# A change to a kernel

A Trainium2 kernel in raw Bass. Each change is traced through the code before it is run; then its result is given, and at the end why.

## The inputs

From the reference program:

~~~python
D_MODEL = 1024
BATCH = 1
SEQ = 1024
DEPTH = 2
N_META = 16
HEAD_DIM = 128
HA = 4
HB = 4
DA = HA * HEAD_DIM
DB = HB * HEAD_DIM
CONV_WIDTH = 4
CHUNK = 64
Q_BLOCK = 128
W_IN_COLS = 4 * DA + 2 * HA + 3 * DB
SSM_WIDTH = D_MODEL
GROUP = 16
N_GROUPS = SSM_WIDTH // GROUP
STATE = 64
D_FF = int(math.ceil(8 * D_MODEL / 3 / 256)) * 256
N_EVEN = (DEPTH + 1) // 2
N_ODD = DEPTH // 2
EPS = 1e-6
kernel_name = "hybrid_deltanet_stickbreak_s5_trunk"
~~~

The reference program's inputs, by name, type and shape:

~~~text
x: float32 [1, 1024, 1024]
meta_tokens: float32 [16, 1024]
norm_mix_pre: float32 [2, 1024]
norm_mix_post: float32 [2, 1024]
norm_ffn_pre: float32 [2, 1024]
norm_ffn_post: float32 [2, 1024]
ffn_w_gate: float32 [2, 1024, 2816]
ffn_w_up: float32 [2, 1024, 2816]
ffn_w_down: float32 [2, 2816, 1024]
hyb_w_in: float32 [1, 1024, 3592]
hyb_conv_w: float32 [1, 4, 1536]
dn_a_log: float32 [1, 4]
dn_dt_bias: float32 [1, 4]
dn_out_norm: float32 [1, 128]
hyb_w_out: float32 [1, 1024, 1024]
ssm_w_in: float32 [1, 1024, 1024]
ssm_lambda_re: float32 [1, 64, 64]
ssm_lambda_im: float32 [1, 64, 64]
ssm_log_step: float32 [1, 64]
ssm_b_re: float32 [1, 64, 64, 16]
ssm_b_im: float32 [1, 64, 64, 16]
ssm_c_re: float32 [1, 64, 16, 64]
ssm_c_im: float32 [1, 64, 16, 64]
ssm_d: float32 [1, 1024]
ssm_w_glu: float32 [1, 1024, 2048]
~~~

## The kernel

This version passes the check below. Parts that the changes do not touch are left out, as marked.

~~~python
from contextlib import ExitStack
import numpy as np
import concourse.bass as bass
from concourse import mybir
F32 = mybir.dt.float32
F32R = mybir.dt.float32r
I32 = mybir.dt.int32
ALU = mybir.AluOpType
ACT = mybir.ActivationFunctionType
P = 128
N_META, SEQ, D = 16, 1024, 1024
T = N_META + SEQ
KT = D // P
HEADS = 4
HD = 128
# ... lines 16 to 25 left out
DQ, DK, DV, DZ, SQ, SK, SV = 0, 4, 8, 12, 16, 20, 24
# ... lines 27 to 32 left out
G_CH, STATE, CH = 16, 64, 8
N_GROUPS = D // G_CH
S_PAIRS = N_GROUPS // 2
# ... lines 36 to 39 left out
GPT = 8
# ... lines 41 to 61 left out
S_LRE, S_LIM, S_LOG, S_BRE, S_BIM, S_CRE, S_CIM, S_D = 0, 32, 64, 96, 608, 1120, 1632, 2144
N_S5 = S_D + N_GROUPS
S5_EARLY_AT = 11100
TOEPLITZ_LAG = PAIRS - KT
B_BC, B_PHB, B_PHA, B_PR, B_MAG8, B_D = 0, 256, 384, 456, 528, 532
# ... lines 67 to 69 left out
N_SET_A, N_SET, N_SET_ALL = 2696, 3720, A_TOEPLITZ + GPT * P
# ... lines 71 to 181 left out
def s5_tables(carve, at):
    p = Places(carve, at)
    p.put("par", N_S5)
# ... lines 185 to 194 left out
def s5_build_views(carve, at):
# ... lines 196 to 202 left out
    p.put("dd", GPT, G_CH)
# ... lines 204 to 210 left out
def s5_views(carve):
    p = Places(carve, 0)
    p.put("y", GPT, NY)
# ... lines 214 to 229 left out
    for s in range(2):
        at = 4 * T + N_SET_A * s
        w = 4 * T + 2 * N_SET_A + (N_SET_ALL - N_SET_A) * s
        z["sets"].append({
# ... lines 234 to 236 left out
            "t": carve(w + 2 * QP * P, GPT, P)})
# ... lines 238 to 249 left out
def trunk(nc, xT, wstream, small_in, const_in, s5_in, outT):
    with ExitStack() as ctx:
# ... lines 252 to 258 left out
        s5_y = nc.dram_tensor("s5_y", (KT, P, GPT * NY), F32, kind="Internal").ap()
        s5_tab = nc.dram_tensor("s5_tab", (P, KT + 1, N_TAB), F32, kind="Internal").ap()
        s5_set = nc.dram_tensor("s5_set", (KT, P, N_SET_ALL), F32, kind="Internal").ap()
        s5_k = nc.dram_tensor("s5_k", (G_CH, KT, GPT, LAGS * G_CH), F32, kind="Internal").ap()
# ... lines 263 to 280 left out
        area = sb("area", [P, AREA])
# ... lines 282 to 349 left out
        s5 = {k: sem("s5_" + k) for k in (
            "params", "act", "angles", "tables", "tab_stored", "t_stored",
# ... lines 352 to 357 left out
        s5_u_in = [x[:, i, :].bitcast(F32).rearrange("p (g j) -> p g j", g=GPT) for x in (act_hi, act_lo) for i in range(2)]
# ... lines 359 to 381 left out
        dve_chain_sem = sem("dve_chain")
# ... lines 383 to 398 left out
        def _(sp):
# ... lines 400 to 408 left out
            def load_u(m):
# ... lines 410 to 416 left out
                sp.dma_start(s5_u_in[m % U_BUFS].rearrange("p g j -> p (g j)"),
                             s5_u[m].rearrange("t (c g) j -> (t c) (g j)", g=GPT)).then_inc(s5[f"u_loaded{m % U_BUFS}"], 16)
            def load_y(m):
                sp.wait_ge(s5["y_stored"], 16 * (m + 2))
                sp.wait_ge(s5["gelu"], m + 1)
                sp.dma_start(z["yh"].rearrange("p (r j) -> p r j", r=CH),
                             s5_y[m].rearrange("(r c) (g j) -> (c g) r j", r=CH, g=GPT)
                             ).then_inc(s5["y_loaded"], 16)
            def copy_toeplitz(m):
                sp.wait_ge(s5["k_stored"], (m + 2) * (16 * CH))
                for t in range(CH):
                    sp.dma_start(s5_set[m][t * G_CH:t * G_CH + G_CH, A_TOEPLITZ:N_SET_ALL].rearrange("c (g w) -> c g w", g=GPT),
# ... lines 429 to 462 left out
            def by_channel(name, slab):
                return slab.rearrange("(g c) w -> c g w", g=GPT) if name[0:3] == "glu" else slab
# ... lines 465 to 512 left out
        def _(pool):
# ... lines 514 to 516 left out
            def split(name, slots, i, before):
                for j, slot in enumerate(slots):
# ... lines 519 to 530 left out
                    if name == "ssm_in":
                        per_block = lambda w: w.rearrange("p (k c g) -> p k c g", c=G_CH, g=GPT)
                        src = stage[:, h, :].rearrange("p (k g c) -> p k c g", c=G_CH, g=GPT)
                        ones_block = ones.rearrange("p (a c g) -> p a c g", a=1, c=G_CH).to_broadcast([P, KT, G_CH, GPT])
# ... lines 535 to 565 left out
        def _(pe):
# ... lines 567 to 975 left out
                for j in range(i + 1):
                    w = min(P, nk - j * P)
                    last = mm(bank[6 + g % 2][:, 0:nq], sv["vt"][hd % 2][0:w, j * P:j * P + P],
                              sv["wt"][g % 2][0:w, j, 0:nq], start=(j == 0), stop=(j == i))
                last.then_inc(sk["o"], 1)
            pe.wait_ge(group_free, 6 + GATE_GROUPS + len(CUTS) * N_PROJ)
            sb_values(0)
            sb_scores(0)
            sb_scores(1)
            for g in range(HEADS * BLOCKS):
                sb_turn(g)
                if g + 2 < HEADS * BLOCKS:
                    sb_scores(g + 2)
                sb_out(g)
                if g % BLOCKS == V_AT and g // BLOCKS < HEADS - 1:
                    sb_values(g // BLOCKS + 1)
            pe.wait_ge(dn["out"], 2)
            pe.wait_ge(sk["o_lo"], HEADS * BLOCKS)
            tile_groups("w_out_a", 0, GROUPS_BEFORE["w_out_a"])
            g0 = GROUPS_BEFORE["w_out_b"]
            cut_groups("w_out_b", 0, g0, 0, range(6))
            for c in (1, 2):
                cut_groups("w_out_b", 0, g0, c, (0, 1))
                norm_sum(1, c - 1, 0)
                cut_groups("w_out_b", 0, g0, c, (2, 3, 4))
                norm_sum(1, c - 1, 1)
                cut_groups("w_out_b", 0, g0, c, (5,))
            ffn(0, 1)
            def ssm_piece(i, c, tiles=range(4)):
                for j in tiles:
                    pe.wait_ge(split_done, split_value("ssm_in", i, j))
                    g = GROUPS_BEFORE["ssm_in"] + 12 * i + 4 * c + j
                    pe.wait_ge(group_free, g + 1)
                    if (i, j) == (0, 0):
                        halved_gemm(bank[4 * c % 6], 0, CUTS[c], 6 + c).then_inc(group_done, 1)
                        continue
                    for k in range(KT):
                        last = gemm(bank[(4 * c + j) % 6], j, k, k, CUTS[c], k == 0, k == KT - 1)
                    last.then_inc(group_done, 1)
            def ssm_late(hs):
                for h in hs:
                    j, c = divmod(h, 3)
                    if c == 0:
                        pe.wait_ge(split_done, split_value("ssm_in", 1, j))
                    if h > 1:
                        pe.wait_ge(group_free, 6 + GROUPS_BEFORE["ssm_in"] + 12 + h - 1)
                    for k in range(KT):
                        last = gemm(bank[6 + h % 2], j, k, k, CUTS[c], k == 0, k == KT - 1)
                    last.then_inc(group_done, 1)
            ssm_piece(0, 0, (0, 1))
            norm_sum(2, 1, 1)
# ... lines 1027 to 1035 stand in the diff
                win = z["win"][m % 4]
                pe.wait_ge(s5[f"win_loaded{m % 4}"], 16 * (m // 4 + 1))
                pe.wait_ge(s5[f"u_loaded{m % U_BUFS}"], (m // U_BUFS + 1) * 16)
                pe.wait_ge(s5["v_read"], m + 1)
                for part in range(2):
                    for q in range(QP):
                        for b in range(2):
                            r = slice(STATE * b, STATE * b + STATE)
                            o = bank[q][r, part * NJ:part * NJ + NJ]
                            last = mm(o, win[part][:, q, r], s5_u_in[m % U_BUFS][:, 2 * q + b, :], start=True, stop=True)
                last.then_inc(s5["v"], 1)
            def s5_outputs(m):
                s, turn = m % 2, m // 2
                w = z["sets"][s]
                half = [slice(STATE * b, STATE * b + STATE) for b in range(2)]
                pe.wait_ge(s5[f"b_loaded{s}"], (turn + 1) * 16)
                pe.wait_ge(s5["y_sb"], m + 1)
                js = slice(FIRST_Y, NJ)
                for q in range(QP):
                    o = [bank[4 + b][:, q * NY:q * NY + NY] for b in range(2)]
                    for b in range(2):
                        mm(o[b], w["t"][:, 2 * q + b, :], s5_u_in[m % U_BUFS][:, 2 * q + b, js], start=True, stop=False)
                    if q == 0:
                        pe.wait_ge(s5["x"], m + 1)
                    for b in range(2):
                        mm(o[b], w["wout"][0][half[b], q, :], z["x"][0][half[b], q, js], start=False, stop=False)
                    for b in range(2):
                        last = mm(o[b], w["wout"][1][half[b], q, :], z["x"][1][half[b], q, js], start=False, stop=True)
                last.then_inc(s5["y"], 1)
            def glu_steps(items, ks):
                for t in items:
                    for v in range(2):
                        j = 2 * (t // 3) + v
                        if ks.start == 0:
                            pe.wait_ge(split_done, split_value("glu_a", 0, j))
                        for k in ks:
                            pe.wait_ge(s5["lo"], k + 1)
                            last = gemm(glu_bank(t, v), slots_of("glu_a")[1][j], k, k, LATE_CUTS[t % 3], k == 0, k == KT - 1)
                        if ks.stop == KT:
                            last.then_inc(group_done, 1)
            ssm_late((0,))
            pe.wait_ge(group_free, 6 + GROUPS_BEFORE["ssm_in"] + 12)
            s5_states(0)
            ssm_late((1, 2))
            s5_states(1)
            ssm_late((3, 4))
            s5_outputs(0)
            s5_states(2)
            ssm_late((5, 6))
            s5_outputs(1)
            s5_states(3)
# ... lines 1087 to 1122 left out
        def _(act):
# ... lines 1124 to 1128 left out
            def norm_load(r, c):
                a, n = cuts_of(r)[c]
                if r == 4 and c == 2:
                    act.wait_ge(nm_stored[0], 16 * 7)
                elif r == 0:
                    pass
                elif c == 2:
                    act.wait_ge(x_ready, 2 * (3 * r + 1))
                elif r > 0:
                    act.wait_ge(x_ready, 2 * (3 * (r - 1) + (3 if c == 0 else 2)))
                act.dma_start(nv["h"][c % 2][:, :, 0:n], stream_in[r][:, :, a:a + n]).then_inc(nm_loaded[c % 2], 16)
# ... lines 1140 to 1157 left out
            def norm_root(r, c, m):
# ... lines 1159 to 1165 left out
                A(rs, rs, ACT.Exp, scale=-0.5).then_inc(nm_root, 1)
# ... lines 1167 to 1174 left out
            def norm_high(r, c):
                a, n = cuts_of(r)[c]
                h = first_h[c] if r == 0 else nv["h"][c % 2]
                for half in range(2):
                    ks = slice(4 * half, 4 * half + 4)
                    act.wait_ge(nm_normed, 2 * (3 * r + c) + half + 1)
                    A(x_hi[:, ks, a:a + n], h[:, ks, 0:n], ACT.Copy).then_inc(nm_high, 1)
            norm_load(0, 0)
# ... lines 1183 to 1188 left out
                act.sem_inc(u_stored[i], 16)
            norm_square(0, 0, 1)
            norm_square(0, 1, 1)
            norm_root(0, 0, 1)
            norm_square(0, 2, 1)
            norm_root(0, 1, 1)
            norm_high(0, 0)
            norm_high(0, 1)
            norm_root(0, 2, 1)
            norm_high(0, 2)
            early = s5_tables(carve, S5_EARLY_AT)
            act.wait_ge(x_ready, 6)
            act.dma_start(early["par"], s5_in).then_inc(s5["params"], 16)
            rows = carve(0, T_ROWS)
            ga, gb = carve(T_ROWS, T_ROWS), carve(2 * T_ROWS, T_ROWS)
            nc.scalar.preload_act_table_set("natural_log_exp_and_others")
            act.wait_ge(nm_normed, 6)
            ch(A(gate_col[0:4, :], small[0:4, A_LOG:A_LOG + 1], ACT.Exp))
            act.wait_ge(gate_dve, 1)
            for c, (a, n) in enumerate(CUTS):
                act.wait_ge(group_done, (1, 2, 5)[c])
                at = FRONT + a
                A(rows[32:36, at:at + n], bank[3 + c][32:36, 0:n], ACT.Exp, scale=-1.0)
                A(ga[0:4, at:at + n], bank[3 + c][0:4, 0:n], ACT.Identity, bias=small[0:4, DT_BIAS:DT_BIAS + 1]
                  ).then_inc(group_free, 1)
            cb, ct, po = conv_views(carve)
            def proj_store(u, s):
                act.dma_start(proj[u][:, FRONT:T_ROWS], po[s % 2]).then_inc(proj_stored[s % 2], 16)
            def conv_tiles(i):
                for s in range(4):
                    u = 4 * i + s
                    par = s % 2
                    act.wait_ge(conv_done, u + 1)
                    for c, (a, n) in enumerate(CUTS):
                        act.wait_ge(group_done, GATE_GROUPS + 3 * u + c + 1)
                        A(cb[par][:, 3 + a:3 + a + n], bank[(3 * s + c) % 6][:, 0:n], ACT.Copy).then_inc(group_free, 1)
                    act.wait_ge(conv_done, u + 3)
                    act.wait_ge(proj_stored[par], (2 * i + s // 2 + 1) * 16)
                    A(po[par], ct[par], ACT.Silu).then_inc(proj_out, 1)
                    act.wait_ge(proj_out, u + 3)
                    proj_store(u, s)
            def plain_tiles(tiles, func, scale=1.0):
                for u in tiles:
                    i, s = divmod(u, 4)
                    par = s % 2
                    act.wait_ge(proj_stored[par], (2 * i + s // 2 + 1) * 16)
                    for c, (a, n) in enumerate(CUTS):
                        act.wait_ge(group_done, GATE_GROUPS + 3 * u + c + 1)
                        last = A(po[par][:, a:a + n], bank[(3 * s + c) % 6][:, 0:n], func, scale=scale)
                        last.then_inc(group_free, 1)
                    act.wait_ge(group_free, 6 + GATE_GROUPS + 3 * u + 3)
# ... lines 1240 to 1245 stand in the diff
            ch(A(gb[0:4, tokens], ga[0:4, tokens], ACT.Abs))
            ch.sync()
# ... lines 1248 to 1253 stand in the diff
                              zeros.rearrange("p (a t) -> p a t", a=1).to_broadcast([P, 4, FRONT])
                              ).then_inc(zeros_written, 16)
            no_lag = (LAGS - CH) * G_CH
# ... lines 1257 to 1286 stand in the diff
            store_turns(0, turn_tables)
            plain_tiles((SQ + 2,), ACT.Copy, HD ** -0.5)
            store_turns(1, turn_tables)
            plain_tiles((SQ + 3,), ACT.Copy, HD ** -0.5)
            v = dn_views(carve)
            b_p, b_up, b_t, b_s0, b_s1, b_x, b_y, b_z = (
                bank[0], up_bank[:, 0:HEADS * HB], up_bank[:, HEADS * HB:2 * HEADS * HB], *bank[3:8])
            nc.scalar.preload_act_table_set("natural_log_exp_and_others")
            for i in range(2):
                act.wait_ge(proj_stored[i], 16 * (1 + FIRST_FILLED // 2))
            act.wait_ge(s5["tab_stored"], 16 * 13)
            act.wait_ge(zeros_written, 16 * 11)
            def dn_load(n):
                w = v[n % 2]
                if n > 1:
                    act.wait_ge(dn["qk_raw"], n - 1)
                    act.wait_ge(dn["qd"], n - 1)
                for m, x in ((DK, "k"), (DQ, "q"), (DV, "v")):
                    act.dma_start(h4(w[x]), proj[m:m + 4, :, n * P:n * P + P].rearrange("m p t -> p m t")
                                  ).then_inc(dn[f"qkv_loaded{n % 2}"], 16)
            def dn_load_z(n):
                if n > 1:
                    act.wait_ge(dn["o_gated"], n - 1)
                act.dma_start(h4(v[n % 2]["z"]), proj[DZ:DZ + 4, :, n * P:n * P + P].rearrange("m p t -> p m t")
                              ).then_inc(dn[f"z_loaded{n % 2}"], 16)
            def filled_evac(group):
                tile, c = divmod(group, len(CUTS))
                a, n = CUTS[c]
                u = FIRST_FILLED + tile
                g = GATE_GROUPS + 3 * u + c
                if c == 0 and tile > 1:
                    act.wait_ge(proj_stored[u % 2], 16 * (1 + u // 2))
                act.wait_ge(group_done, g + 1)
                A(filled_out[u % 2][:, a:a + n], (bank[c] if tile == 0 else fill_bank)[:, 0:n], ACT.Copy
                  ).then_inc(group_free, 1)
                if c == len(CUTS) - 1:
                    act.wait_ge(group_free, 6 + g + 1)
                    act.dma_start(proj[u][:, FRONT:T_ROWS], filled_out[u % 2]).then_inc(proj_stored[u % 2], 16)
            def filled_evac_at(n, lev):
                if n and lev in (1, 4):
                    filled_evac(len(CUTS) + 2 + 2 * (n - 1) + lev // 4)
            act.wait_ge(gate_dve, GATE_DVE)
            for n in range(2):
                dn_load(n)
            act.wait_ge(cols_done, 1)
            A(v["cols"][:, 0:8, :], bank[6].rearrange("p (a b) -> p a b", b=64)[:, :, 0:HEADS], ACT.Copy)
            A(v["cols"][:, 8, :], bank[7][:, 0:HEADS], ACT.Copy).then_inc(cols_ready, 1)
            for n in range(2):
                dn_load_z(n)
            def dn_square(n, x, r, used):
                act.wait_ge(dn[f"qkv_loaded{n % 2}"], 48 * (n // 2 + 1))
                act.wait_ge(dn[used], n)
                A(v[r], v[n % 2][x], ACT.Square).then_inc(dn["squares"], 1)
            def dn_square_k(n):
# ... lines 1341 to 1346 left out
            def dn_exp_k(n):
                ch.sync()
                A(v["rk"], v["rk"], ACT.Exp, scale=-0.5).then_inc(dn["rk"], 1)
            def dn_ln_q(n):
                act.wait_ge(dn["sums"], 2 * n + 2)
                ch(A(v["rq"], b_x, ACT.Ln, scale=float(HD), bias=sb_eps[:, 1:2]))
            def dn_exp_q(n):
                ch.sync()
                A(v["rq"], v["rq"], ACT.Exp, scale=-0.5).then_inc(dn["rq"], 1)
            def dn_decay(n):
                w = v[n % 2]
                act.wait_ge(dn["expo"], n + 1)
                A(w["lt"], w["lt"], ACT.Exp).then_inc(dn["decay"], 1)
                A(w["ecol"], w["ecol"], ACT.Exp).then_inc(dn["ecol"], 1)
            def dn_eg(n):
                act.wait_ge(dn["expo"], n + 1)
                A(v[n % 2]["eg"], b_y, ACT.Exp).then_inc(dn["eg"], 1)
            def dn_vt(n):
# ... lines 1365 to 1367 left out
                A(v[n % 2]["vt"], b_z, ACT.Copy).then_inc(dn["vt"], 1)
            def dn_p_sb(n, lev):
                act.wait_ge(dn["p"], level_event(n, lev) + 1)
                r = half_rows[1] if lev == LEVELS - 1 else slice(0, P)
                A(v[n % 2]["p"][r], blocks2(b_p)[r], ACT.Copy).then_inc(dn["p_sb"], 1)
                filled_evac_at(n, lev)
            def dn_vn_sb(n):
                act.wait_ge(dn["vn"], n + 1)
                A(v[n % 2]["t2"], b_s1, ACT.Copy).then_inc(dn["vn_sb"], 1)
            def dn_o_scale(n):
# ... lines 1378 to 1384 left out
                ch(A(w["ss"], w["ss"], ACT.Ln, scale=1.0 / HD, bias=eps_col))
                ch.sync()
                A(w["ss"], w["ss"], ACT.Exp, scale=-0.5).then_inc(dn["o_scale"], 1)
            def dn_high(half):
                A(x_hi[:, 2 * half:2 * half + 2, :], dn_result[half], ACT.Copy).then_inc(dn["o_hi"], 1)
# ... lines 1390 to 1449 left out
            def load_head(hd):
                for m, x in ((SV, "v"), (SQ, "q"), (SK, "k")):
# ... lines 1452 to 1465 left out
            def sb_value_evac(hd):
                for n, j0 in enumerate(range(0, BLOCKS, 4)):
                    act.wait_ge(sk["w_t"], value_group(hd) + n + 1)
                    r, w = (slice(0, P), 4 * P) if n < 2 else (slice(0, TAIL), P)
                    A(sv["vt"][hd % 2][r, j0 * P:j0 * P + w], bank[4 + (value_group(hd) + n) % 2][r, 0:w], ACT.Copy
# ... lines 1471 to 1482 left out
            def sb_evac(g):
# ... lines 1484 to 1487 left out
                for n, j0 in enumerate(range(0, i + 1, 4)):
# ... lines 1489 to 1492 left out
                    A(sv["wt"][g % 2][k, j0:j0 + nj, 0:nq],
                      bank[4 + t % 2][k, 0:nj * P].rearrange("p (j q) -> p j q", j=nj)[:, :, 0:nq], ACT.Copy
                      ).then_inc(sk["wt_sb"], 1)
            def sb_high(g):
                q0, nq, _ = query_block(g % BLOCKS)
                act.wait_ge(sk["o"], g + 1)
                A(x_hi[:, HEADS + g // BLOCKS, q0:q0 + nq], bank[6 + g % 2][:, 0:nq], ACT.Copy).then_inc(sk["o_hi"], 1)
# ... lines 1500 to 1515 left out
            norm_load(1, 0)
            norm_load(1, 1)
            def w_out_a():
                for s in range(2):
                    for c, (a, n) in enumerate(CUTS):
                        act.wait_ge(group_done, GROUPS_BEFORE["w_out_a"] + 3 * s + c + 1)
                        A(acc[:, s, a:a + n], bank[3 * s + c][:, 0:n], ACT.Copy).then_inc(group_free, 1)
            def w_out_b(c, js):
                a, n = CUTS[c]
                for j in js:
                    act.wait_ge(group_done, GROUPS_BEFORE["w_out_b"] + 6 * c + j + 1)
                    A(acc[:, 2 + j, a:a + n], bank[j][:, 0:n], ACT.Copy).then_inc(group_free, 1)
# ... lines 1528 to 1541 left out
            norm_load(1, 2)
# ... lines 1543 to 1552 left out
            def ffn(layer, r):
                base = layer * PAIRS
                gate, f = ffn_views(carve)
                def step(i, st, first=False):
# ... lines 1557 to 1560 left out
                    A(gate[st % 2][:, 0:n], bank[2 * (st % 2)][:, 0:n], ACT.Silu).then_inc(silu_done, 1)
# ... lines 1562 to 1564 left out
                    A(act_hi[:, st % 2, a:a + n], f[st % 2][:, 0:n], ACT.Copy).then_inc(act_high, 1)
# ... lines 1566 to 1569 left out
                def build_win(m, part):
# ... lines 1571 to 1573 left out
                    A(zb["win"][part].rearrange("p q s -> p (q s)"), bank[7], ACT.Copy).then_inc(s5["win"], 1)
                def store_build(m):
# ... lines 1576 to 1578 left out
                    for t in range(CH):
                        act.dma_start(s5_k[:, m, :, t * G_CH:t * G_CH + G_CH],
                                      zb["k"][t * G_CH:t * G_CH + G_CH].rearrange("p (g c) -> p g c", g=GPT)
# ... lines 1582 to 1590 left out
                for st in (3, 4, 5):
                    step(0, st, True)
                if layer == 0:
                    act.sem_inc(s5["win"], 1)
                    act.sem_inc(s5["set_stored"], 16)
                    act.sem_inc(s5["k_stored"], 16 * CH)
                    act.wait_ge(x_ready, 2 * (3 * r + 3))
                    load_tab(0)
                    with act.Fori(1, end - 1) as i:
                        for st in range(6):
                            step(i, st)
                            if st in (2, 3):
                                build_win(i - 1, st - 2)
                        store_build(i - 1)
                        load_tab(i)
                    for st in range(3):
                        step(end - 1, st)
                    act.wait_ge(s5["set_stored"], 16 * KT + 16)
                    act.wait_ge(s5["k_stored"], 16 * CH * (KT + 1))
                    act.wait_ge(s5["tab_loaded"], 16 * KT + 16)
                    norm_load(r + 1, 0)
                    norm_load(r + 1, 1)
                    for st in range(3, 6):
                        step(end - 1, st)
                else:
                    norm_load(r + 1, 0)
                    norm_load(r + 1, 1)
                    with act.Fori(1, end) as i:
                        for st in range(6):
                            step(i, st)
                for st in (0, 1, 2):
                    step(end, st)
                norm_square(r + 1, 0, 0)
                step(end, 3)
                norm_root(r + 1, 0, 0)
                step(end, 4)
                if r + 1 == 4:
                    norm_store(4, 0)
                    norm_square(4, 1, 0)
                    norm_load(4, 2)
                    step(end, 5)
                    norm_root(4, 1, 0)
                    norm_square(4, 2, 0)
                    norm_root(4, 2, 0)
                    norm_store(4, 1)
                    norm_store(4, 2)
                    return
                norm_square(r + 1, 0, 1)
                norm_store(r + 1, 0)
                norm_root(r + 1, 0, 1)
                norm_square(r + 1, 1, 0)
# ... lines 1642 to 1648 stand in the diff
            ffn(0, 1)
            z = s5_views(carve)
            def ssm_evac(i, c, js):
                a, n = CUTS[c]
                for j in js:
                    g = GROUPS_BEFORE["ssm_in"] + 4 * c + j
                    ut = acc[:, j, a:a + n].rearrange("p (s j) -> p s j", s=CH)
                    act.wait_ge(nm_resid, 2 * (3 + c + 1))
                    act.wait_ge(group_done, g + 1)
                    A(ut.rearrange("p s j -> p j s"), bank[(4 * c + j) % 6][:, 0:n].rearrange("p (j s) -> p j s", s=CH),
                      ACT.Copy).then_inc(group_free, 1)
                    act.wait_ge(group_free, 6 + g + 1)
                    act.dma_start(s5_u[j][:, :, a // CH:(a + n) // CH].rearrange("s c j -> c s j"), ut
                                  ).then_inc(u_stored[j], 16)
            def ssm_late_evac(hs):
                for h in hs:
                    j, c = divmod(h, 3)
                    a, n = CUTS[c]
                    g = GROUPS_BEFORE["ssm_in"] + 12 + h
                    ut = spare_slots[0][:, h % 3 * CW:h % 3 * CW + n].rearrange("p (s j) -> p s j", s=CH)
                    if h > 2:
                        act.wait_ge(u_moved[h % 3], 16 * (h // 3))
                    act.wait_ge(group_done, g + 1)
                    A(ut.rearrange("p s j -> p j s"), bank[6 + h % 2][:, 0:n].rearrange("p (j s) -> p j s", s=CH),
                      ACT.Copy).then_inc(group_free, 1)
                    act.wait_ge(group_free, 6 + g + 1)
# ... lines 1675 to 1693 stand in the diff
            gelu_out = [z["yg"], spare_slots[1][:, 0:SEQ]]
            def s5_out(m):
                act.wait_ge(s5["y"], m + 1)
                act.wait_ge(s5["y_stored"], m * 16 + 16)
                A(z["y"].rearrange("p (q b) j -> p b q j", b=2), psum[:, 4:6, :].rearrange("p b (q j) -> p b q j", q=QP),
                  ACT.Copy).then_inc(s5["y_sb"], 1)
                act.wait_ge(s5["y_sb"], m + 2)
                act.dma_start(s5_y[m], z["y"].rearrange("p g j -> p (g j)")).then_inc(s5["y_stored"], 16)
            def s5_gelu(m):
                act.wait_ge(s5["y_loaded"], (m + 1) * 16)
                if m > 1:
                    act.wait_ge(s5["lo"], m - 1)
                A(gelu_out[m % 2].rearrange("p (j s) -> p s j", s=CH),
                  z["yh"].rearrange("p (r j) -> p r j", r=CH)[:, ::-1, :], ACT.Gelu_apprx_tanh).then_inc(s5["gelu"], 1)
            def s5_high(m):
                act.wait_ge(s5["gelu"], m + 2)
                A(x_hi[:, m, N_META:T], gelu_out[m % 2], ACT.Copy).then_inc(s5["hi"], 1)
            ssm_late_evac(range(0, 5))
            for i in range(4):
                act.wait_ge(u_stored[i], 16 * 4)
            s5_out(0)
            ssm_late_evac(range(5, 7))
            s5_out(1)
            ssm_late_evac(range(7, 9))
            s5_gelu(0)
            s5_out(2)
            ssm_late_evac(range(9, 12))
            s5_out(3)
            s5_high(0)
            s5_gelu(1)
            s5_high(1)
            s5_gelu(2)
            s5_high(2)
            for m in range(4, KT):
                s5_out(m)
                s5_gelu(m - 1)
                s5_high(m - 1)
            s5_gelu(KT - 1)
            s5_high(KT - 1)
            gate, _f = ffn_views(carve)
            act.wait_ge(s5["lo"], KT)
            norm_load(3, 0)
            norm_load(3, 1)
            def glu_sigmoid(items):
                for t in items:
                    n = LATE_CUTS[t % 3 if t < 15 else (t - 15) // 3][1]
                    act.wait_ge(group_done, GROUPS_BEFORE["glu_a"] + 2 * t + 2)
                    act.wait_ge(glu_mul, t + 2)
                    A(gate[t % 2][:, 0:n], glu_bank(t, 1)[:, 0:n], ACT.Sigmoid).then_inc(glu_gate, 1)
            glu_sigmoid(range(18))
            norm_square(3, 0, 0)
# ... lines 1745 to 1754 left out
            norm_load(3, 2)
# ... lines 1756 to 1767 left out
        def _(dve):
# ... lines 1769 to 1799 left out
            def norm_low(r, c):
                a, n = cuts_of(r)[c]
                h = first_h[c] if r == 0 else nv["h"][c % 2]
                for half in range(2):
                    ks = slice(4 * half, 4 * half + 4)
                    dve.wait_ge(nm_high, 2 * (3 * r + c) + half + 1)
                    V.tensor_tensor(x_lo[:, ks, a:a + n], h[:, ks, 0:n], x_hi[:, ks, a:a + n].bitcast(F32), sub
                                    ).then_inc(x_ready, 1)
            V.memset(sb_eps[:, 0:1], EPS).then_inc(eps_ready, 1)
            V.memset(sb_eps[:, 1:2], EPS * HD).then_inc(eps_ready, 1)
# ... lines 1810 to 1822 left out
            norm_low(0, 0)
            norm_low(0, 1)
            norm_pre(0, 2)
            norm_low(0, 2)
# ... lines 1827 to 1834 left out
            with dve.Fori(0, 3) as i:
                ch.enter(i, 0, 12)
                for s in range(4):
                    u, par = 4 * i + s, s % 2
                    dve.wait_ge(group_free, 6 + GATE_GROUPS + 3 * u + 3)
                    dve.wait_ge(proj_out, u + 1)
                    ch(V.tensor_scalar(ct[par], cb[par][:, 3:3 + T], small[:, bass.ds(W_CONV + 4 * u + 3, 1)], None, mul))
                    for j in (2, 1, 0):
                        ch.sync()
                        ins = V.scalar_tensor_tensor(out=ct[par], in0=cb[par][:, j:j + T],
                                                     scalar=small[:, bass.ds(W_CONV + 4 * u + j, 1)], in1=ct[par],
# ... lines 1846 to 1872 left out
            def s5_early():
                z = s5_tables(carve, S5_EARLY_AT)
                par = z["par"]
                lre, lim = par[:, S_LRE:S_LRE + 32], par[:, S_LIM:S_LIM + 32]
# ... lines 1877 to 1910 left out
                b3 = lambda at: par[:, at:at + 512].rearrange("p (q c) -> p q c", c=G_CH)
                bre, bim = b3(S_BRE), b3(S_BIM)
# ... lines 1913 to 1957 left out
                dve.sem_inc(s5["tables"], 1)
# ... lines 1959 to 2191 left out
            for c in range(2):
                norm_post(1, c)
                norm_pre(1, c)
                norm_low(1, c)
            def ffn(layer, r):
# ... lines 2197 to 2218 left out
                step(0, 2)
                norm_pre(r, 2)
                norm_low(r, 2)
                for st in (3, 4, 5):
                    step(0, st)
                for c in range(3):
                    add_down(0, c, True)
                if layer == 0:
                    for x in zb["cc"]:
                        ch(V.memset(x, 0.0))
                    ch.sync()
                    with dve.Fori(1, end - 1) as i:
                        ch.enter(i, 1, BUILD_MARKS)
                        for st in range(6):
                            step(i, st)
                            if st == 0:
                                build_in(i - 1)
                            if st == 1:
                                build_out(i - 1)
                            if st == 2:
                                build_phases(i - 1)
                            if st == 5:
                                build_k(i - 1)
                        for c in range(3):
                            add_down(i, c)
                    ch.leave(end - 2)
                else:
                    with dve.Fori(1, end - 1) as i:
                        for st in range(6):
                            step(i, st)
                        for c in range(3):
                            add_down(i, c)
                for st in range(6):
                    step(end - 1, st)
                add_down(end - 1, 0)
                add_down(end - 1, 1)
                step(end, 0)
                step(end, 1)
                add_down(end - 1, 2)
                step(end, 2)
                add_down(end, 0)
                step(end, 3)
                norm_post(r + 1, 0)
                step(end, 4)
                add_down(end, 1)
                if r + 1 == 4:
                    step(end, 5)
                    add_down(end, 2)
                    norm_post(4, 1)
                    norm_post(4, 2)
# ... lines 2269 to 2277 stand in the diff
                                  for i in range(4))
            powers = [tab[:, B_PR + 36 * i:B_PR + 36 * i + 36].rearrange("p (q s) -> p q s", s=CH + 1) for i in range(2)]
            w4 = [P, QP, CH, G_CH]
            a_in, a_out = ([x[:, :, o:o + CH].rearrange("p q (s c) -> p q s c", c=1).to_broadcast(w4) for x in powers]
                           for o in (1, 0))
            over_steps = lambda x: x.rearrange("p q (s c) -> p q s c", s=1).to_broadcast(w4)
            v4 = lambda x: x.rearrange("p q (s c) -> p q s c", s=CH)
            t512 = [x[:, 0:QP * P].rearrange("p (q s c) -> p q s c", q=QP, s=CH) for x in zb["tmp"]]
            w9 = [P, QP, 9, 16]
            t576 = [x.rearrange("p (q a b) -> p q a b", q=QP, b=16) for x in zb["tmp"]]
            by_a = [tab[:, B_PHA + 36 * i:B_PHA + 36 * i + 36].rearrange("p (q a o) -> p q a o", q=QP, o=1).to_broadcast(w9)
                    for i in range(2)]
            by_b = [tab[:, B_PHB + 64 * i:B_PHB + 64 * i + 64].rearrange("p (q o b) -> p q o b", q=QP, o=1).to_broadcast(w9)
                    for i in range(2)]
            halves = [slice(STATE * b, STATE * b + STATE) for b in range(2)]
            def build_in(m):
                dve.wait_ge(s5["tab_loaded"], 16 * (m + 1))
                cmul(v4(zb["m"][0]), v4(zb["m"][1]), a_in[0], a_in[1], over_steps(bre), over_steps(bim), t512[0], t512[1])
                for b, r in enumerate(halves):
                    ch(V.tensor_copy(zb["cc"][0][r, :, b, :], cre[r]))
                    ch(V.tensor_scalar(zb["cc"][1][r, :, b, :], cim[r], -1.0, None, mul))
                ch.sync()
                dve.sem_inc(s5["m"], 1)
            def build_out(m):
                dve.wait_ge(s5["set_stored"], 16 * m + 16)
                cmul(v4(zb["wout"][0]), v4(zb["wout"][1]), a_out[0], a_out[1], over_steps(cre), over_steps(cim),
                     t512[0], t512[1])
                ch(V.tensor_scalar(zb["wout"][1], zb["wout"][1], -1.0, None, mul))
            def build_phases(m):
                o4 = lambda x: x.rearrange("p q (a b) -> p q a b", b=16)
                cmul(o4(zb["ph"][0]), o4(zb["ph"][1]), by_a[0], by_a[1], by_b[0], by_b[1], t576[0], t576[1])
                ch(V.tensor_copy(zb["m8"], tab[:, B_MAG8:B_MAG8 + QP].rearrange("p (q o) -> p q o", o=1)
                                 .to_broadcast([P, QP, NJ])))
                d3 = tab[:, B_D:B_D + GPT].rearrange("p (g c) -> p g c", c=1).to_broadcast([P, GPT, G_CH])
                lag0 = ident[:, P - G_CH:P].rearrange("p (g c) -> p g c", g=1).to_broadcast([P, GPT, G_CH])
                tt(zb["dd"], d3, lag0, mul)
                ch.sync()
                ch(V.memset(zb["m8"][:, :, 0:1], 0.0))
            def build_k(m):
                dve.wait_ge(s5["k"], m + 1)
                dve.wait_ge(s5["k_stored"], (m + 1) * (16 * CH))
                ch(V.tensor_tensor(zb["k"], bank[7][:, 0:P], zb["dd"].rearrange("p g c -> p (g c)"), add))
                ch.sync()
# ... lines 2321 to 2328 stand in the diff
            for part in range(2):
                ch(V.memset(z["x"][part][:, :, 0:1], 0.0))
            ch.sync()
            def s5_scan(m):
                w, rot = z["sets"][m % 2], z["rot"]
                f_re, f_im = (x[:, :, 0:NJ] for x in w["ph"])
                v = psum[:, 0:QP, 0:2 * NJ].rearrange("p q (c j) -> p q c j", c=2)
                turned, summed = z["rot_pairs"]
                by_pair = lambda x: x.rearrange("p c q j -> p q c j")
                flat = lambda x: x.rearrange("p q j -> p (q j)")
                flat2 = lambda x: x.rearrange("p c q j -> p (c q j)")
                dve.wait_ge(s5[f"a_loaded{m % 2}"], 16 * (m // 2 + 1))
                dve.wait_ge(s5["v"], m + 1)
                tt(by_pair(turned), f_re.rearrange("p q (c j) -> p q c j", c=1).to_broadcast([P, QP, 2, NJ]), v, mul)
                tt(rot[2], f_im, v[:, :, 1, :], mul)
                ch(V.scalar_tensor_tensor(out=rot[3], in0=f_im, scalar=-1.0, in1=v[:, :, 0, :], op0=mul, op1=mul))
                ch.sync()
                dve.sem_inc(s5["v_read"], 1)
                tt(flat2(turned), flat2(turned), flat2(summed), add)
                ch.sync()
                for part in range(2):
                    ch(V.tensor_tensor_scan(flat(rot[2 + part]), flat(w["m8"]), flat(rot[part]), 0.0, mul, add))
                ch.sync()
                x = z["x_pair"][:, :, :, 1:NJ + 1]
                if m:
                    dve.wait_ge(s5["y"], m)
                tt(x, f_re.rearrange("p (c q) j -> p c q j", c=1).to_broadcast([P, 2, QP, NJ]), summed, mul)
                ch(V.scalar_tensor_tensor(out=rot[0], in0=f_im, scalar=-1.0, in1=rot[3], op0=mul, op1=mul))
                tt(rot[1], f_im, rot[2], mul)
                ch.sync()
                tt(x, x, turned, add)
                ch.sync()
                dve.sem_inc(s5["x"], 1)
            gelu_out = [z["yg"], spare_slots[1][:, 0:SEQ]]
            LOWS_BEHIND = {4: (0,), 5: (1,), 6: (2, 3), 7: (4, 5, 6, 7)}
            def s5_low(m):
                dve.wait_ge(s5["hi"], m + 1)
                V.tensor_tensor(x_lo[:, m, N_META:T], gelu_out[m % 2], x_hi[:, m, N_META:T].bitcast(F32), sub).then_inc(s5["lo"], 1)
            dve.sem_inc(s5["v_read"], 1)
            for m in range(KT):
                s5_scan(m)
                for done in LOWS_BEHIND.get(m, ()):
                    s5_low(done)
            gate, _f = ffn_views(carve)
            def glu_product(items):
                for t in items:
                    c = t % 3 if t < 15 else (t - 15) // 3
                    m = t // 3 if t < 15 else 5 + (t - 15) % 3
                    a, n = LATE_CUTS[c]
                    dve.wait_ge(glu_gate, t + 1)
                    V.tensor_tensor(acc[:, m, a:a + n], glu_bank(t, 0)[:, 0:n], gate[t % 2][:, 0:n], mul
# ... lines 2380 to 2385 left out
            norm_low(3, 0)
# ... lines 2387 to 2391 left out
            norm_low(3, 1)
            ffn(1, 3)
def kernel(**inputs):
# ... lines 2395 to 2410 left out
    da = HEADS * HD
# ... lines 2412 to 2441 left out
    d_rows = np.zeros((P, N_GROUPS), np.float32)
    d_rows[P - G_CH:] = f["ssm_d"][0].reshape(N_GROUPS, G_CH).T
    s5 = np.concatenate([
        pairs(f["ssm_lambda_re"][0]), pairs(f["ssm_lambda_im"][0]),
        pairs(np.repeat(f["ssm_log_step"][0][:, None], STATE, axis=1)),
        pairs(f["ssm_b_re"][0]).reshape(P, -1), pairs(f["ssm_b_im"][0]).reshape(P, -1),
        pairs(f["ssm_c_re"][0].swapaxes(1, 2)).reshape(P, -1), pairs(f["ssm_c_im"][0].swapaxes(1, 2)).reshape(P, -1),
        d_rows],
# ... lines 2450 to 2462 left out
~~~

## The check

Each version is built for the chip and then run in the instruction-level simulator with its race detector on. The run must end, and the outputs must be finite and agree with the reference within bounds. A version can fail by a data race, a semaphore race, a deadlock, NaN or inf, wrong values, a read of memory that it has not written, or a refusal by the build. The simulator fills memory that was never written with NaN and refuses most reads of bytes that still belong to an earlier tile.

## Change 1, to the kernel above

~~~diff
--- before.py
+++ after.py
@@ -1027,9 +1027,9 @@
             ssm_piece(0, 0, (2,))
             norm_sum(2, 2, 0)
             ssm_piece(0, 0, (3,))
-            ssm_piece(0, 1, (0, 1, 2))
+            ssm_piece(0, 1, (0,))
             norm_sum(2, 2, 1)
-            ssm_piece(0, 1, (3,))
+            ssm_piece(0, 1, (1, 2, 3))
             ssm_piece(0, 2)
             z = s5_views(carve)
             def s5_states(m):
@@ -1240,6 +1240,7 @@
                     proj_store(u, s)
             with act.Fori(0, 3) as i:
                 conv_tiles(i)
+            plain_tiles((DZ,), ACT.Silu)
             nc.scalar.preload_act_table_set("natural_log_exp_and_others")
             act.wait_ge(group_free, 6 + GATE_GROUPS)
             tokens = slice(FRONT, T_ROWS)
@@ -1248,6 +1249,9 @@
             ch(A(gb[0:4, tokens], gb[0:4, tokens], ACT.Exp, scale=-1.0))
             ch.sync()
             A(gb[0:4, tokens], gb[0:4, tokens], ACT.Ln, bias=1.0).then_inc(gate_act, 1)
+            act.wait_ge(s5["params"], 16)
+            A(early["dt"], early["par"][:, S_LOG:S_LOG + 32], ACT.Exp).then_inc(s5["act"], 1)
+            plain_tiles((DZ + 1,), ACT.Silu)
             zeros = carve(18300, FRONT)
             for g in range(4):
                 act.dma_start(proj[4 * g:4 * g + 4, :, 0:FRONT].rearrange("m p t -> p m t"),
@@ -1257,30 +1261,29 @@
             act.dma_start(s5_k.rearrange("c m g w -> c (m g) w")[:, :, CH * G_CH:LAGS * G_CH],
                           zeros[0:G_CH, 0:no_lag].rearrange("p (a t) -> p a t", a=1).to_broadcast([G_CH, KT * GPT, no_lag])
                           ).then_inc(zeros_written, 16)
-            act.wait_ge(s5["params"], 16)
             def by_tile(x):
                 return x.rearrange("p (m w) -> p m w", m=KT)
             def tab_store(at, x, size):
                 act.dma_start(s5_tab[:, 0:KT, at:at + size], by_tile(x)).then_inc(s5["tab_stored"], 16)
             tab_store(B_BC + 128, early["par"][:, S_CRE:S_CRE + 512], 64)
+            plain_tiles((DZ + 2,), ACT.Silu)
             tab_store(B_BC + 192, early["par"][:, S_CIM:S_CIM + 512], 64)
-            tab_store(B_D, early["par"][:, S_D:S_D + N_GROUPS], GPT)
-            A(early["dt"], early["par"][:, S_LOG:S_LOG + 32], ACT.Exp).then_inc(s5["act"], 1)
-            plain_tiles((DZ, DZ + 1), ACT.Silu)
             act.wait_ge(s5["angles"], 1)
             A(early["mag"], early["lr"], ACT.Exp)
             A(early["mag8"], early["lr"], ACT.Exp, scale=float(CH))
             A(early["sin"], early["ang"], ACT.Sin)
             A(early["half"], early["ang"], ACT.Sin, scale=0.5).then_inc(s5["act"], 1)
-            plain_tiles((DZ + 2, DZ + 3), ACT.Silu)
+            plain_tiles((DZ + 3,), ACT.Silu)
             act.wait_ge(s5["act"], 2)
             tab_store(B_MAG8, early["mag8"], QP)
-            plain_tiles((SQ, SQ + 1), ACT.Copy, HD ** -0.5)
-            act.wait_ge(s5["tables"], 1)
+            plain_tiles((SQ,), ACT.Copy, HD ** -0.5)
+            tab_store(B_D, early["par"][:, S_D:S_D + N_GROUPS], GPT)
+            plain_tiles((SQ + 1,), ACT.Copy, HD ** -0.5)
             def store_turns(i, names):
                 for x, at, size in names:
                     tab_store(at + QP * size * i, early[x][i].rearrange("p q s -> p (q s)"), QP * size)
             turn_tables = (("ph_b", B_PHB, 16), ("ph_a", B_PHA, 9), ("pr", B_PR, 9))
+            act.wait_ge(s5["tables"], 1)
             tab_store(B_BC, early["par"][:, S_BRE:S_BRE + 512], 64)
             tab_store(B_BC + 64, early["par"][:, S_BIM:S_BIM + 512], 64)
             act.dma_start(s5_tab[:, KT, :], early["par"][:, 0:N_TAB]).then_inc(s5["tab_stored"], 16)
@@ -1642,7 +1645,6 @@
                 norm_high(r + 1, 0)
                 step(end, 5)
                 norm_root(r + 1, 1, 0)
-                norm_load(r + 1, 2)
                 norm_square(r + 1, 1, 1)
                 norm_store(r + 1, 1)
             act.sem_inc(down_done, 1)
@@ -1675,19 +1677,20 @@
                     act.dma_start(s5_u[4 + j][:, :, a // CH:(a + n) // CH].rearrange("s c j -> c s j"), ut
                                   ).then_inc(u_moved[h % 3], 16)
             ssm_evac(0, 0, (0, 1))
+            norm_load(2, 2)
             norm_root(2, 1, 1)
             norm_square(2, 2, 0)
             ssm_evac(0, 0, (2,))
             norm_high(2, 1)
             norm_root(2, 2, 0)
             ssm_evac(0, 0, (3,))
-            ssm_evac(0, 1, (0,))
             norm_square(2, 2, 1)
             norm_store(2, 2)
-            ssm_evac(0, 1, (1, 2))
+            ssm_evac(0, 1, (0,))
             norm_root(2, 2, 1)
-            ssm_evac(0, 1, (3,))
+            ssm_evac(0, 1, (1,))
             norm_high(2, 2)
+            ssm_evac(0, 1, (2, 3))
             ssm_evac(0, 2, range(4))
             act.sem_inc(s5["y_sb"], 1)
             act.sem_inc(s5["y_stored"], 16)
@@ -2269,9 +2272,9 @@
                     return
                 norm_pre(r + 1, 0)
                 step(end, 5)
-                norm_low(r + 1, 0)
                 add_down(end, 2)
                 norm_post(r + 1, 1)
+                norm_low(r + 1, 0)
             zb = s5_build_views(carve, A1)
             tab = zb["tab"]
             bre, bim, cre, cim = (tab[:, B_BC + 64 * i:B_BC + 64 * i + 64].rearrange("p (q c) -> p q c", c=G_CH)
@@ -2321,8 +2324,8 @@
                 dve.sem_inc(s5["k_sb"], 1)
             ffn(0, 1)
             norm_pre(2, 1)
+            norm_low(2, 1)
             norm_post(2, 2)
-            norm_low(2, 1)
             norm_pre(2, 2)
             norm_low(2, 2)
             z = s5_views(carve)
~~~

### Trace

1. Hunks in order.
   - PE: `norm_sum(2, 2, 1)` moves from behind three tiles of `ssm_piece(0, 1, ...)` to behind one.
   - Act, projections: `plain_tiles((DZ,))` goes ahead of the gate logarithm. The `params` wait and the `dt` Exp (`s5["act"]`) go ahead of the zero-fill DMAs. The later z and q tiles are interleaved with `tab_store` calls, the S_D store moves behind tile SQ, and the `tables` wait moves down behind the store helper.
   - Act, end of ffn: `norm_load(r + 1, 2)` is removed.
   - Act, ssm: `norm_load(2, 2)` is added behind `ssm_evac(0, 0, (0, 1))`, and the cut 1 evacuations are reordered around the norm calls.
   - DVE, end of ffn: `norm_low(r + 1, 0)` moves behind `norm_post(r + 1, 1)`.
   - DVE, after ffn: `norm_low(2, 1)` moves ahead of `norm_post(2, 2)`.

2. Does tile order or buffer parity change on Act? The plain sequence remains 12, 13, 14, 15, 16, 17, 18, 19. Tile 12 has i=3, s=0 and waits `proj_stored[0]` >= 7*16 = 112. With tile 12 at parity 0, its predecessors are conv tiles 0, 2, ..., 10, six stores; the formula at u=0 asks for 16 before any store, so the base is 16 and 16+96 = 112 is reached. Tile 13 is alike on parity 1. Tile 19 waits (8+1+1)*16 = 160, which is 16 plus the nine odd tiles 1 to 17. The counts hold.

3. Does tile 12 ahead of the gate work clobber `ga`? Conv tiles already write `cb` and `po` between the write of `ga` and its read, so these regions must be disjoint for twelve tiles' worth of data to leave the gate intact. `act.wait_ge(group_free, 6 + GATE_GROUPS)` is already exceeded after tile 12, and it still implies that the `ga` writes are complete. `gate_act` rises later by one tile. Could tile 12 need it? Its printed Act waits are `proj_stored` and `group_done`. The PE and DVE lines for this stretch are left out, and no printed line makes projection groups wait for the gate.

4. Does the early `dt` Exp read unloaded bytes? `act.wait_ge(s5["params"], 16)` stands right in front of it, and the only transfer on that semaphore is the `early["par"]` load. The full 16 means landed, as the Trainium skill's DMA page states. The Exp runs under `natural_log_exp_and_others`, just preloaded, a set that holds exp. Every `tab_store` still follows the wait.

5. Could DVE, released sooner by `s5["act"]` = 1, overwrite `zeros` or S_CRE while DMAs read them? Before, those DMAs were issued first, but nobody awaited their completion before the increment; the completion waits are `tab_stored` 16*13 and `zeros_written` 16*11, much further down. Issue order gave no protection, so an overlap would already have been two unordered accesses. The same reasoning covers S_D, whose new place lies after `angles`: DVE was free then too. The BRE and BIM stores, which take values DVE derives, remain behind `act.wait_ge(s5["tables"], 1)`.

6. Totals for `tab_stored`: CRE, CIM, MAG8, D make 4; BRE, BIM make 6; the slab KT makes 7; two turns of three make 13. The wait of 16*13 is met. `s5["act"]` rises by 1 with `dt`, by 1 with `half`, and the wait for 2 stays after both. No dependency of `dt` on `angles` runs backward, since `dt` precedes it.

7. Does the removed load matter elsewhere? With r=3 the function returns before that line, so only r=1 loses it, and `norm_load(2, 2)` replaces it once. Its wait is 2*(3*2+1) = 14. `x_ready` is 6 after r=0, 12 after r=1, 14 after `norm_low(2, 0)`. So the load into `h[0]` starts only after DVE has read `h[0]`, and `norm_low` had waited `nm_high` 13 and 14, so Act's reads are finished too. The order of loads on `nm_loaded[0]` is unchanged.

8. Can the DVE move at the ffn end deadlock? New DVE order: `norm_pre(2,0)`, step 5, `add_down(end,2)`, `norm_post(2,1)`, `norm_low(2,0)`. Act order: `norm_high(2,0)`, step 5, `norm_root(2,1,0)`, `norm_square(2,1,1)`, `norm_store(2,1)`, then `ssm_evac`. If the load had stayed ahead of `norm_square(2,1,1)`, it would still only wait for post(2,1), which takes the m=0 root already issued. As written, Act reaches the x_ready wait later still. PE first needs the new x at `halved_gemm(..., 6 + 0)`; that comes before `norm_sum(2,1,1)`, while post(2,1) needs the m=0 sum from the ffn tail, which is left out. The chain points forward.

9. PE, Act and DVE around cut 2:
   - PE: piece(0,0) j=0,1; sum(2,1,1); j=2; sum(2,2,0); j=3; piece(0,1) j=0; sum(2,2,1); j=1,2,3; piece(0,2).
   - Act: evac 0,1; load; root(2,1,1); square(2,2,0); evac 2; high(2,1); root(2,2,0); evac 3; square(2,2,1); store; evac(0,1,0); root(2,2,1); evac(0,1,1); high(2,2); evac(0,1) j=2,3; cut 2.
   - DVE: pre(2,1), low(2,1), post(2,2), pre(2,2), low(2,2).
   
   low(2,1) waits `nm_high` 15 and 16 from high(2,1), which follows root(2,1,1) and pre(2,1). high(2,1) needs nothing of post(2,2). post(2,2) takes root(2,2,0), fed by sum(2,2,0), with square(2,2,0) issued earlier. square(2,2,1) follows post(2,2). PE's piece(0,1) j=0 needs x_ready 16 from low(2,1). sum(2,2,1) then feeds root(2,2,1), pre(2,2), high(2,2), low(2,2), x_ready 18, piece(0,2). No back edge.

10. PSUM banks: local group 4c+j sits on bank (4c+j)%6 and waits for the group six back. Groups 4 and 5 need the last `w_out_b` groups; 6 and 7 need locals 0 and 1, evacuated first; 8 to 11 need locals 2 to 5, and local 5 is (0,1,1), ahead of high(2,2). Act's evacuation order remains 0 to 11, so `group_free` values keep their meaning.

11. Do shared norm buffers get overwritten sooner? square(2,2,0) still follows root(2,1,1), whose sum has consumed the prior squares; square(2,2,1) still follows root(2,2,0), and root(2,2,1) comes after the square that needs post(2,2)'s result. `ssm_evac` writes `acc` of cuts 0 and 1 behind `nm_resid` 8 and 10, the counts after post(2,0) and post(2,1); square(2,2,0) reads cut 2 columns. The bodies of `norm_square`, `norm_post`, `norm_sum` are left out; their calls keep the same relative order for r=2.

12. Weighing: the orders and counts close in every printed line. The riskiest new access is the late DMA into `h[0]`, closed by `act.wait_ge(x_ready, 2 * (3 * r + 1))` = 14; next is the earlier `dt` Exp, closed by the `params` wait. What remains open are left-out bodies. The forecast is a pass.

Verdict before the run: it passes the check (chance of passing: 86 in 100).

### Result

The version passed the check. It also gave the right result on a Trainium2 chip.

## Why change 1 passed

A near version failed with a data race:

~~~text
RaceCondition: Single-core race (core 0)
READ(area) without proper synchronization with prior op WRITE(area) which is DVE instruction #126, but this READ is only synchronized with DVE instructions through #101. The current op is SDMA packets on HWDGE queue of Activation (qActDynamicHW) engines 0,1,2,3,4,5,6,7,8,9,10,11,12,13,14,15 (#26 on engine 0).
Prior Instruction I-14746 : DVE TensorTensor wait:S[dve_chain]>=76 out=[dt.float32@area_set+11196:[[19264, 128], [1, 512]]] in=[dt.float32@area_set+11196:[[19264, 128], [1, 512]], dt.float32@area_set+16540:[[19264, 128], [1, 512]]] op=AluOpType.subtract  update:S[dve_chain]++1
[cut]
~~~

From that version to this one:

~~~diff
--- before.py
+++ after.py
@@ -1277,7 +1277,5 @@
             act.wait_ge(s5["act"], 2)
             tab_store(B_MAG8, early["mag8"], QP)
-            tab_store(B_BC, early["par"][:, S_BRE:S_BRE + 512], 64)
             plain_tiles((SQ,), ACT.Copy, HD ** -0.5)
-            tab_store(B_BC + 64, early["par"][:, S_BIM:S_BIM + 512], 64)
             tab_store(B_D, early["par"][:, S_D:S_D + N_GROUPS], GPT)
             plain_tiles((SQ + 1,), ACT.Copy, HD ** -0.5)
@@ -1286,6 +1284,8 @@
                     tab_store(at + QP * size * i, early[x][i].rearrange("p q s -> p (q s)"), QP * size)
             turn_tables = (("ph_b", B_PHB, 16), ("ph_a", B_PHA, 9), ("pr", B_PR, 9))
+            act.wait_ge(s5["tables"], 1)
+            tab_store(B_BC, early["par"][:, S_BRE:S_BRE + 512], 64)
+            tab_store(B_BC + 64, early["par"][:, S_BIM:S_BIM + 512], 64)
             act.dma_start(s5_tab[:, KT, :], early["par"][:, 0:N_TAB]).then_inc(s5["tab_stored"], 16)
-            act.wait_ge(s5["tables"], 1)
             store_turns(0, turn_tables)
             plain_tiles((SQ + 2,), ACT.Copy, HD ** -0.5)
~~~

The easiest place to break is the moved `act.wait_ge(s5["tables"], 1)`. The change carries it past the helper definition, but it still stands ahead of `tab_store(B_BC, early["par"][:, S_BRE:S_BRE + 512], 64)`, the BIM store and the slab copy of `early["par"][:, 0:N_TAB]`. DVE raises that semaphore by `dve.sem_inc(s5["tables"], 1)`, printed below the B views of `s5_early`; the lines between are left out.

The near version issued the BRE store right after the MAG8 store, the BIM store one tile later, and the slab copy before the wait. Its message names an in-place subtract at `area_set+11196`, 512 wide. With S5_EARLY_AT = 11100 and S_BRE = 96, that is exactly the BRE field. The reading DMA is on the Activation queue, ordered with DVE only through #101, while the write is #126: the waits before it do not cover the final B values. The message does not name the DMA's source line; likely it is the early BRE store. The message agrees with the Trainium skill's overview: engines run independently and synchronize only through semaphores.

CRE, CIM and D are stored without the `tables` wait in the passing version too, and its run raised no race on them. The moved `norm_load(2, 2)` does not overtake DVE's reads of `h[0]` in `norm_low(2, 0)`, because it waits for `x_ready` 14, which that call reaches.

The trace in hindsight. The forecast was right. Step 5 decided it: the BRE and BIM stores "remain behind `act.wait_ge(s5["tables"], 1)`", the ordering whose loss the near run shows. Step 6 recounts to 13 stores, step 7 to `x_ready` 14, step 2 to 112 and 160. One detail of step 3 is false: the printed Act waits of tile 12 also include `act.wait_ge(group_free, 6 + GATE_GROUPS + 3 * u + 3)`, which follows the tile's own increments of `group_free` and does not wait for the gate, so the step's conclusion stands. Steps 3, 5, 8, 9 and 11 rested partly on left-out lines: projection waits, `s5_early` writes, the x waits of `halved_gemm`, and the norm bodies. The pass settles those doubts for this version in the simulator, and the chip gave the right result. Step 12 ranked the `h[0]` load and the `dt` Exp as riskiest; the near run shows the BRE store was a real exposure, which step 5 had already closed.

To carry over. When DMA stores of a table are moved around a semaphore wait, check for each stored field whether another engine rewrites it in place, and that the wait for the final write still precedes every DMA reading it, whole-slab copies included.
